# A change to a kernel

A Trainium2 kernel in Tile. Each change is traced through the code before it is run; then its result is given, and at the end why.

## The inputs

From the reference program:

~~~python
D_MODEL = 1024
BATCH = 1
SEQ = 128
DEPTH = 2
DEC_BATCH = 1
DEC_SEQ = 1024
PAST_LEN = 128
GRID_W = 64
N_EVEN = (DEPTH + 1) // 2
N_ODD = DEPTH // 2
HEAD_DIM = 64
ATTN_WIDTH = D_MODEL // 2
N_Q_HEADS = ATTN_WIDTH // HEAD_DIM
N_KV_HEADS = N_Q_HEADS // 4
Q_PER_KV = N_Q_HEADS // N_KV_HEADS
KV_WIDTH = N_KV_HEADS * HEAD_DIM
CONV_WIDTH = D_MODEL - ATTN_WIDTH
WINDOW = 128
BLOCK = 128
ROPE_BASE = 10000.0
ROPE_FREQS = HEAD_DIM // 4
ATTN_SCALE = HEAD_DIM ** -0.5
NEG = -1e30
POOL_WIDTH = D_MODEL
POOL_SIZES = (2, 4, 8, 16)
N_POOL_GROUPS = len(POOL_SIZES)
POOL_GROUP = POOL_WIDTH // N_POOL_GROUPS
EPS = 1e-6
EVEN_SIZES = (CONV_WIDTH, CONV_WIDTH, CONV_WIDTH, CONV_WIDTH, ATTN_WIDTH, KV_WIDTH, KV_WIDTH, ATTN_WIDTH)
EVEN_IN = sum(EVEN_SIZES)
EVEN_SPLITS = tuple(int(s) for s in np.cumsum(EVEN_SIZES)[:-1])
ODD_IN = 2 * POOL_WIDTH
kernel_name = "hybrid_diffusion_prefix_conv_swa_pool_step"
_first_inputs = setup_inputs
_narrow_inputs = setup_inputs
~~~

The reference program's inputs, by name, type and shape:

~~~text
x_prompt: float32 [1, 128, 1024]
x_sample: float32 [1, 1024, 1024]
cache_k: float32 [1, 1, 128, 2, 64]
cache_v: float32 [1, 1, 128, 2, 64]
c: float32 [1, 1024]
c_ctx: float32 [1024]
ada_w_e: float32 [1, 1024, 3072]
ada_b_e: float32 [1, 3072]
norm_g_e: float32 [1, 1024]
w_in_e: float32 [1, 1024, 3328]
conv_w: float32 [1, 3, 512]
conv_b: float32 [1, 512]
q_norm_g: float32 [1, 64]
k_norm_g: float32 [1, 64]
sink: float32 [1, 8]
w_out_e: float32 [1, 1024, 1024]
ada_w_o: float32 [1, 1024, 3072]
ada_b_o: float32 [1, 3072]
norm_g_o: float32 [1, 1024]
w_in_o: float32 [1, 1024, 2048]
pool_w: float32 [1, 4, 256, 256]
pool_scale: float32 [1, 1024]
w_out_o: float32 [1, 1024, 1024]
~~~

## The kernel

This version passes the check below. Parts that the changes do not touch are left out, as marked.

~~~python
from contextlib import ExitStack
import numpy as np
import concourse.bass as bass
import concourse.tile as tile
from concourse import mybir
from concourse._compat import with_exitstack
F32 = mybir.dt.float32
F32R = mybir.dt.float32r
AF = mybir.ActivationFunctionType
ALU = mybir.AluOpType
AX = mybir.AxisListType
PSUM = bass.MemoryType.PSUM
DRAM = bass.MemoryType.DRAM
P = 128
D = 1024
KT = D // P
NT = 9
CH = 384
NCH = 3
TOK = NT * P
# ... lines 21 to 23 left out
R_BE, R_GE, R_BO, R_GO, R_CW, R_CB, R_PS, R_END = 0, 24, 32, 56, 64, 76, 80, 88
U0, U1, UW = 8, 152, 1184
def f32(ap):
    return ap.bitcast(F32)
class Clock:
    def __init__(self):
        self.t, self.q, self.every = 0, {}, []
    def later(self, k, fn):
        self.q.setdefault(self.t + k, []).append(fn)
    def at(self, t, fn):
        self.q.setdefault(t, []).append(fn)
    def tick(self):
        self.t += 1
        for fn in self.q.pop(self.t, ()):
            fn()
        for fn in self.every:
            fn(self.t)
    def drain(self):
        while self.q:
            self.tick()
@with_exitstack
def trunk(ctx, tc, i, o):
    nc = tc.nc
    ctx.enter_context(tc.manual_schedule())
    S = ctx.enter_context(tc.tile_pool(name="S", bufs=1))
    ps = ctx.enter_context(tc.tile_pool(name="ps", bufs=1, space=PSUM))
    dram = ctx.enter_context(tc.tile_pool(name="dram", bufs=1, space=DRAM))
    V, A, T, G, Q = nc.vector, nc.scalar, nc.tensor, nc.gpsimd, nc.sync
    ck = Clock()
    later, tick = ck.later, ck.tick
    def acc(n=512):
        return ps.tile([P, n], F32, tag="acc", bufs=2, name="acc")
    def ptr(shape, dt=F32):
        return ps.tile(shape, dt, tag="tr", bufs=3, name="tr")
    def psc(n=512):
        return ps.tile([P, n], F32, tag="sc", bufs=2, name="sc")
    def po():
        return ps.tile([P, 512], F32, tag="o", bufs=1, name="po")
    def tt():
        return S.tile([P, 1024], F32, tag="t", bufs=2, name="t")
    def raw():
        return S.tile([P, 1024], F32, tag="raw", bufs=2, name="raw")
    def half_tile():
        return S.tile([P, 512], F32, tag="sg", bufs=2, name="sg")
    def wide():
        return S.tile([P, TOK], F32, tag="wide", bufs=1, name="wide")
    def split(hi, lo, src, eng=V):
        A.copy(hi, src)
        eng.tensor_tensor(out=lo, in0=src, in1=f32(hi), op=ALU.subtract)
    ident = S.tile([P, P], F32, name="ident")
# ... lines 74 to 78 left out
    Lp = tc.tile_pool(name="L0", bufs=1, side="left")
    L = Lp.__enter__()
    rows = L.tile([P, P], F32, name="rows")
    crow = L.tile([16, P], F32, name="crow")
    colT = S.tile([P, R_END], F32, name="colT")
    bp1 = L.tile([P, 8], F32, name="bp1")
# ... lines 85 to 89 left out
    c4 = L.tile([P, KT, 4], F32R, name="c4")
    ss = S.tile([P, 16], F32, name="ss")
    rstd = S.tile([P, 16], F32, name="rstd")
    sh_e = L.tile([P, KT, 2], F32, name="sh_e")
    s1_e = L.tile([P, KT, 2], F32, name="s1_e")
# ... lines 95 to 99 left out
    def load_rows(dst, r0, src):
        Q.dma_start(out=dst[r0:r0 + src.shape[0], :], in_=src)
    def vec(name):
        return i[name].rearrange("a (k p) -> (a k) p", p=P)
    load_rows(crow, 0, i["c_ctx"].rearrange("(k p) -> k p", p=P))
    load_rows(crow, 8, vec("c"))
    Q.dma_start(out=ident, in_=i["k_ident"])
    xs_dram, xp_dram = i["x_sample"][0], i["x_prompt"][0]
    def x_rows(src_p, src_s, t):
        return src_p if t == 0 else src_s[(t - 1) * P:t * P, :]
    def rsqrt(r, sq, scale, n, eng=G):
        m = S.tile([P, 10], F32, tag="nm_", bufs=2, name="nm_")[:, :n]
        eng.tensor_scalar(out=m, in0=sq, scalar1=scale, scalar2=EPS, op0=ALU.mult, op1=ALU.add)
        A.activation(r, sq, AF.Sqrt, scale=scale, bias=epsc)
        V.reciprocal(out=r, in_=r)
        eng.tensor_tensor(out=m, in0=m, in1=r, op=ALU.mult)
        eng.tensor_tensor(out=m, in0=m, in1=r, op=ALU.mult)
        eng.tensor_scalar(out=m, in0=m, scalar1=-0.5, scalar2=1.5, op0=ALU.mult, op1=ALU.add)
        eng.tensor_tensor(out=r, in0=r, in1=m, op=ALU.mult)
    def preload(fn):
        A.activation(ss[:, 15:16], epsc, fn)
    class Stream:
        def __init__(self, srcs):
            self.srcs, self.n_f, self.n_s, self.raws, self.w = srcs, 0, 0, {}, {}
            self.limit = len(srcs)
        def fetch(self, upto):
            while self.n_f < min(upto, self.limit):
                r = raw()
                src = self.srcs[self.n_f]
                v = r.rearrange("p (a b) -> p a b", a=src.shape[1])
# ... lines 130 to 141 stand in the diff
                self.w[self.n_s] = (wh, wl)
                self.n_s += 1
                self.fetch(self.n_s + 2)
        def start(self, k):
            self.split(k + 1)
            return self.w.pop(k)
    def wsrc(w, c0, n=P):
        return w[:, c0:c0 + n].rearrange("(k p) c -> p k c", p=P)
    def mm3(p, kt, lh, ll, rh, rl, first, last):
        T.matmul(p, lh, rh, start=first, stop=False)
        T.matmul(p, lh, rl, start=False, stop=False)
        T.matmul(p, ll, rh, start=False, stop=last)
    def zchunk(w, c, hh, hl, done):
        wh, wl = w
        p = acc(CH)
        sl = slice(c * CH, (c + 1) * CH)
        for kt in range(KT):
            mm3(p, kt, wh[:, kt, :], wl[:, kt, :], hh[:, kt, sl], hl[:, kt, sl], kt == 0, kt == KT - 1)
            if kt == KT - 1:
                later(2, lambda: done(c, p))
            if kt % 2 == 1:
                tick()
    def ztile(st, job, hh, hl, done, chunks=range(NCH)):
        w = st.start(job)
        later(3, lambda: st.split(job + 2))
        for c in chunks:
            zchunk(w, c, hh, hl, done)
    win = i["w_in_e"][0]
    C_BG, C_CG, C_XS, C_GA, C_Q, C_GB = 0, 512, 1024, 1536, 2048, 2816
    even_jobs = [("cg", 0), ("xs", 0), ("bg", 0)] + [("ga", j) for j in range(4)]
    even_jobs += [(part, j) for j in range(1, 4) for part in ("bg", "cg", "xs")] + [("gb", j) for j in range(4)]
    c0_of = {"bg": C_BG, "cg": C_CG, "xs": C_XS, "ga": C_GA, "gb": C_GB}
    st_e = Stream([wsrc(win, c0_of[part] + j * P) for part, j in even_jobs])
    X0 = S.tile([P, 4, 1024], F32, tag="y", bufs=2, name="X0")
    X1 = S.tile([P, 4, 1024], F32, tag="y", bufs=2, name="X1")
    X8 = tt()
    xt = [X0[:, k] for k in range(4)] + [X1[:, k] for k in range(4)] + [X8]
    hh = S.tile([P, KT, TOK], F32R, tag="hh", bufs=1, name="hh")
    hl = S.tile([P, KT, TOK], F32R, tag="hl", bufs=1, name="hl")
# ... lines 181 to 195 stand in the diff
    load_rows(rows, R_GO, vec("norm_g_o"))
# ... lines 197 to 208 stand in the diff
    preload(AF.Sqrt)
    V.tensor_copy(identr, ident)
    V.tensor_copy(c4[:, :, 0:2], sc2.rearrange("p a k -> p k a"))
    V.tensor_tensor(out=c4[:, :, 2:4], in0=sc2.rearrange("p a k -> p k a"), in1=f32(c4[:, :, 0:2]), op=ALU.subtract)
    def small_cols():
        pr = po()
# ... lines 215 to 319 stand in the diff
    Q.dma_start(out=gains[:, 0, :], in_=i["q_norm_g"].to_broadcast([P, 64]))
    Q.dma_start(out=gains[:, 1, :], in_=i["k_norm_g"].to_broadcast([P, 64]))
    Q.dma_start(out=sinkb, in_=i["sink"].to_broadcast([P, 8]))
    V.tensor_scalar(out=nsink, in0=sinkb, scalar1=-1.0, scalar2=None, op0=ALU.mult)
    class AdaSums:
        def __init__(self, groups, get, bufs, get_s, rows=1):
            self.get, self.bufs, self.get_s, self.rows, self.loads, self.steps, self.aw = get, bufs, get_s, rows, [], [], {}
            for n, (src, third, half, bias, dst) in enumerate(groups):
                c0 = third * D + half * 512
                for kt in range(KT):
                    if kt % rows == 0:
                        self.loads.append((n, kt, src[kt * P:(kt + rows) * P, c0:c0 + 512].rearrange("(r p) c -> p r c", p=P)))
                    self.steps.append(lambda n=n, kt=kt: self.accum(n, kt))
                if bias is not None:
                    bias = bias[0:1, third * D + half * 512:third * D + half * 512 + 512]
                fin = lambda cond, half=half, dst=dst: self.fin(cond, half, dst)
                self.steps += [lambda bias=bias: (self.bias(bias), self.prep(0)), lambda: None, lambda: None,
                               lambda fin=fin: (fin(0), self.prep(1)), lambda: None, lambda: None, lambda fin=fin: fin(1)]
            self.n_l = 0
        def fetch(self, upto):
            while self.n_l < min(upto, len(self.loads)):
                n, kt, src = self.loads[self.n_l]
                w = self.get().rearrange("p (r c) -> p r c", c=512)
                Q.dma_start(out=w, in_=src)
                for r in range(self.rows):
                    self.aw[n, kt + r] = w[:, r]
                self.n_l += 1
        def accum(self, n, kt):
            self.fetch((n * KT + kt) // self.rows + 1)
            w = self.aw.pop((n, kt))
            if kt == 0:
                self.p = [psc(), psc()]
            for cond in range(2):
                c = sc2[:, cond, kt:kt + 1]
                if kt == 0:
                    V.tensor_scalar(out=self.p[cond], in0=w, scalar1=c, scalar2=None, op0=ALU.mult)
                else:
                    V.scalar_tensor_tensor(out=self.p[cond], in0=w, scalar=c, in1=self.p[cond], op0=ALU.mult, op1=ALU.add)
            self.fetch((n * KT + kt + 1) // self.rows + self.bufs)
        def bias(self, src):
            self.b = None
            if src is not None:
                self.b = half_tile()
                Q.dma_start(out=self.b[:1, :], in_=src)
        def prep(self, cond):
            self.s = self.get_s()
            split(self.s[:, 0, :], self.s[:, 1, :], self.p[cond])
        def fin(self, cond, half, dst):
            p = ptr([P, 512])
            for k in range(2):
                T.matmul(p[:2, :], onesr, self.s[:, k, :], start=(k == 0), stop=(k == 1))
            r = half_tile()
            if self.b is None:
                A.copy(r[:1, :], p[:1, :])
            else:
                V.tensor_tensor(out=r[:1, :], in0=p[:1, :], in1=self.b[:1, :], op=ALU.add)
            Q.dma_start(out=dst[cond:cond + 1, half * 512:(half + 1) * 512], in_=r[:1, :])
        def hold(self):
            self.bufs = 0
        def move(self, get, bufs):
            self.get = get
# ... lines 381 to 384 left out
        def pump(self):
            if self.steps:
                self.steps.pop(0)()
    sums = {k: dram.tile([2, D], F32, name="sum_" + k) for k in ("gate_e", "sh", "sc", "gate_o")}
    Lp = tc.tile_pool(name="L1", bufs=1, side="left")
    L = Lp.__enter__()
    Ap = tc.tile_pool(name="A1", bufs=1, side="right")
    ada_pool = Ap.__enter__()
    Rp = tc.tile_pool(name="R1", bufs=1, side="right")
    R = Rp.__enter__()
    def aw_in(pool, bufs):
        return lambda: pool.tile([P, 512], F32, tag="aw", bufs=bufs, name="aw")
    ada = AdaSums([(wae, 2, h, i["ada_b_e"], sums["gate_e"]) for h in range(2)]
                  + [(i["ada_w_o"][0], th, h, None, sums[k]) for th, k in ((0, "sh"), (1, "sc")) for h in range(2)],
                  aw_in(ada_pool, 2), 2, lambda: ada_pool.tile([P, 2, 512], F32R, tag="as", bufs=1, name="as"))
    wq_h = R.tile([P, KT, 512], F32R, name="wq_h")
    wq_l = R.tile([P, KT, 512], F32R, name="wq_l")
    wkv_h = L.tile([P, KT, 256], F32R, name="wkv_h")
    wkv_l = L.tile([P, KT, 256], F32R, name="wkv_l")
    L1 = tc.tile_pool(name="L1w", bufs=1, side="left")
    ada.move(aw_in(L1.__enter__(), 5), 5)
    yc = S.tile([P, 4, TOK], F32, tag="y", bufs=2, name="yc")
    qo = S.tile([P, NT, 4, P], F32, tag="y", bufs=2, name="qo")
    def load_cols(src, dst_h, dst_l, k0, nk, wait):
        r = tt()
# ... lines 410 to 452 stand in the diff
            A.activation(sg, sg if batched else z, AF.Silu)
            V.tensor_tensor(out=y, in0=y, in1=sg.rearrange("p (a b) -> p a b", b=P), op=ALU.mult)
        if not batched:
            fin(y, half_tile()[:, :CH])
            return
        if c == 0:
            cv["p"] = wide()
        p = cv["p"]
        A.copy(p[:, cs_(c)], z)
        if c == NCH - 1:
            later(1, lambda: fin(qo[:, :, ft, :], p))
    conv_parts = {"cg": conv_cg, "xs": conv_xs, "bg": conv_bg, "ga": conv_ga}
    def even_tile(n, batched=False):
        part, j = even_jobs[n]
        if part == "gb":
# ... lines 468 to 476 stand in the diff
    ck.every.append(pump_ada)
# ... lines 478 to 492 stand in the diff
    Lk = L1.__enter__()
    kn = Lk.tile([P, NT, P], F32, name="kn")
    vn = Lk.tile([P, NT, P], F32, name="vn")
    box = {}
    def load_rope():
        box["rope"] = S.tile([P, 2, NB, 64], F32, tag="wide", bufs=1, name="rope")
        Q.dma_start(out=box["rope"], in_=i["k_rope"])
    later(4, load_rope)
    def heads(ap):
        return ap.rearrange("p (h d) -> p h d", d=64)
    def qkv_tile(t):
        pq, pk = acc(), ptr([P, 256])
        sl = slice(t * P, (t + 1) * P)
        s10 = S.tile([P, 10], F32, tag="s10", bufs=2, name="s10")
        r10 = S.tile([P, 10], F32, tag="r10", bufs=2, name="r10")
        qn = Lk.tile([P, 640], F32, tag="qn", bufs=1, name="qn")
        q3 = heads(qn)
        qdst = qo[:, t].rearrange("p a b -> p (a b)")
        def e0():
            box["sq"] = tt()
            A.activation(box["sq"][:, 0:512], pq, AF.Square)
            V.tensor_tensor(out=q3[:, 0:8], in0=heads(pq), in1=gains[:, 0:1, :].to_broadcast([P, 8, 64]), op=ALU.mult)
        def e1():
            sq = box["sq"]
            A.activation(sq[:, 512:640], pk[:, 0:128], AF.Square)
            V.tensor_tensor(out=q3[:, 8:10], in0=heads(pk[:, 0:128]), in1=gains[:, 1:2, :].to_broadcast([P, 2, 64]), op=ALU.mult)
            A.copy(vn[:, t, :], pk[:, 128:256])
            V.reduce_sum(s10, heads(sq[:, :640]), axis=AX.X)
            rsqrt(r10, s10, 1.0 / 64, 10)
        def e2():
# ... lines 523 to 525 left out
            t2 = tt()
# ... lines 527 to 530 left out
            for f in range(2):
                V.tensor_tensor(out=r5[:, :, :, f, :], in0=q5[:, :, :, 1 - f, :], in1=sn[:, :, f, :].unsqueeze(1).to_broadcast([P, 10, 2, 16]), op=ALU.mult)
            V.tensor_tensor(out=q3, in0=q3, in1=rope[:, 0, t - 1, :].unsqueeze(1).to_broadcast([P, 10, 64]), op=ALU.mult)
            V.tensor_tensor(out=t2[:, :640], in0=qn, in1=t2[:, :640], op=ALU.add)
            box.setdefault("n", []).append(heads(t2[:, :640]))
        def e3():
            n = box["n"].pop(0)
            if t >= NT - 2:
                kdst = heads(kn[:, t, :]).unsqueeze(2) if t < NT - 1 else kds[2][:, 3]
                e = kdst.shape[2]
                V.tensor_tensor(out=heads(qdst), in0=n[:, 0:8], in1=r10[:, 0:8].unsqueeze(2).to_broadcast([P, 8, 64]), op=ALU.mult)
                V.tensor_tensor(out=kdst, in0=n[:, 8:10].unsqueeze(2).to_broadcast([P, 2, e, 64]),
                                in1=r10[:, 8:10].unsqueeze(2).unsqueeze(3).to_broadcast([P, 2, e, 64]), op=ALU.mult)
            for h in range(10 if t < NT - 2 else 0):
                dst = qdst[:, h * 64:(h + 1) * 64] if h < 8 else kn[:, t, (h - 8) * 64:(h - 7) * 64]
                A.activation(dst, n[:, h, :], AF.Copy, scale=r10[:, h:h + 1])
            if t == 0:
                Q.dma_start(out=o["new_cache_k"][0, 0].rearrange("t h d -> t (h d)"), in_=kn[:, 0, :])
                Q.dma_start(out=o["new_cache_v"][0, 0].rearrange("t h d -> t (h d)"), in_=vn[:, 0, :])
            if t in KD_AT:
                KD_AT[t]()
        for kt in range(KT):
            mm3(pq, kt, hh[:, kt, sl], hl[:, kt, sl], wq_h[:, kt, :], wq_l[:, kt, :], kt == 0, kt == KT - 1)
            if kt % 2 == 1:
                if kt == KT - 1:
                    later(2, e0)
                tick()
        for kt in range(KT):
            mm3(pk, kt, hh[:, kt, sl], hl[:, kt, sl], wkv_h[:, kt, :], wkv_l[:, kt, :], kt == 0, kt == KT - 1)
            if kt % 4 == 3:
# ... lines 561 to 564 left out
                tick()
    kds = []
    def kd_tile(get, srcs):
        kd = get().rearrange("p (b g e d) -> p b g e d", g=2, e=2, d=64)
        for b, src in srcs:
            for g in range(2):
                for e in range(2):
                    Q.dma_start(out=kd[:, b:b + src.shape[1], g, e, :], in_=src[:, :, g * 64:(g + 1) * 64])
        kds.append(kd)
    KD_AT = {0: lambda: kd_tile(half_tile, ((0, kn[:, 0:1, :]), (1, i["cache_k"][0].rearrange("b t h d -> t b (h d)")))),
# ... lines 575 to 581 left out
    def odd_cols():
        for n, key in enumerate(("sh", "sc")):
            for cond in range(2):
                Q.dma_start(out=cols_o[:, n, cond, :], in_=sums[key][cond].rearrange("(k p) -> p k", p=P))
    def odd_mod():
        sv, cvw = (cols_o[:, n].rearrange("p a k -> p k a") for n in range(2))
        bc = lambda r: colT[:, r:r + 8].unsqueeze(2).to_broadcast([P, KT, 2])
        V.tensor_tensor(out=sh_o, in0=sv, in1=bc(R_BO), op=ALU.add)
        V.tensor_tensor(out=s1_o, in0=cvw, in1=bc(R_BO + 8), op=ALU.add)
        V.scalar_tensor_tensor(out=s1_o, in0=s1_o, scalar=1.0, in1=bc(R_GO), op0=ALU.add, op1=ALU.mult)
# ... lines 592 to 599 left out
    kvc = half_tile()
    vc = kvc[:, 0:128]
    Q.dma_start(out=vc, in_=i["cache_v"][0, 0].rearrange("t h d -> t (h d)"))
# ... lines 603 to 605 left out
    def cols(s, c0):
        return kT[s][:, :, c0 * P:(c0 + 1) * P]
    def v_split(v0, nb, src):
        dst = vt[:, :, v0:v0 + nb]
        split(dst[:, :, :, 0, :], dst[:, :, :, 1, :], src.rearrange("p b (g d) -> p g b d", g=2))
    def kv_ends():
        p = ptr([P, 2, 2, P])
        for b in range(2):
            for g in range(2):
                T.transpose(p[:, b, g, :], kds[0][:, b, g].rearrange("p a b -> p (a b)"), ident)
        def place():
            split(cols(0, P_POS), cols(1, P_POS), p[:, 0])
            split(cols(0, C_POS[0]), cols(1, C_POS[0]), p[:, 1])
            for c in C_POS[1:]:
                A.copy(cols(0, c), f32(cols(0, C_POS[0])))
                V.tensor_copy(cols(1, c), f32(cols(1, C_POS[0])))
            v_split(9, 1, vn[:, 0:1, :])
            v_split(8, 1, vc.unsqueeze(1))
        later(1, place)
    def kv_half(half, g):
        p = ptr([P, 4, P])
        for b in range(4):
            T.transpose(p[:, b, :], kds[1 + half][:, b, g].rearrange("p a b -> p (a b)"), ident)
        def place():
            dst = [k[:, g, 6 * half * P:6 * (half + 1) * P].rearrange("p (a b) -> p a b", a=2)[:, :, 0:2 * P] for k in kT]
            split(*dst, p.rearrange("p (a c) b -> p a (c b)", a=2))
# ... lines 632 to 637 left out
    at = {}
    def segs(t):
# ... lines 640 to 646 left out
        c0 = col_of(n - 1)
        order = [8 if c in C_POS else c - c // 3 for c in range(c0, c0 + 4)]
        return c0, 4, order, 128
# ... lines 650 to 657 left out
    def att_qd(u):
# ... lines 659 to 661 left out
        split(qd[:, :, 0, :], qd[:, :, 1, :], src, G)
    def att_qT(u):
        p = ptr([P, 4, P], F32R)
        for h in range(4):
            T.transpose(p[:, h, :], ab["qd"][:, units.index(u) % 2, h].rearrange("p a b -> p (a b)"), identr)
        at[u, "pq"] = p
    def att_qc(u):
        qT = ab["qT"][:, units.index(u) % 2, :]
        A.copy(qT, f32(at.pop((u, "pq")).rearrange("p a b -> p (a b)")))
# ... lines 671 to 673 left out
    def att_sc(u, hs):
        t, g = u
        c0, n = segs(t)[:2]
        for h in hs:
            p = psc()
            for s in range(2):
                T.matmul(p[:, :n * P], at[u, "qT"][:, h * P:(h + 1) * P], kT[s][:, g, c0 * P:(c0 + n) * P], start=(s == 0), stop=(s == 1))
            at[u, "ps", h] = p
    def att_max(u, hs):
# ... lines 683 to 685 left out
        for h in hs:
            s = L.tile([P, 512], F32, tag="s", bufs=10, name="s")
            at[u, "s", h] = s
            V.tensor_tensor_reduce(out=s[:, :nk], in0=at.pop((u, "ps", h))[:, :nk], in1=mask[:, m0:m0 + nk],
                                   op0=ALU.add, op1=ALU.max, scale=1.0, scalar=-3e38, accum_out=at[u, "mx"][:, h:h + 1])
        hsl, gs = slice(hs[0], hs[-1] + 1), slice(4 * g + hs[0], 4 * g + hs[-1] + 1)
        V.scalar_tensor_tensor(out=at[u, "nm"][:, hsl], in0=at[u, "mx"][:, hsl], scalar=-0.125, in1=nsink[:, gs], op0=ALU.mult, op1=ALU.min)
    def att_exp(u, hs):
        nk = nkeys(u) * P
        for h in hs:
            s = at[u, "s", h][:, :nk]
            A.activation(s, s, AF.Exp, scale=0.125, bias=at[u, "nm"][:, h:h + 1], accum_out=at[u, "dn"][:, h:h + 1])
    def att_es(u):
        g = u[1]
        V.tensor_tensor(out=at[u, "es"], in0=at[u, "nm"], in1=sinkb[:, 4 * g:4 * g + 4], op=ALU.add)
    def att_ee(u):
        A.activation(at[u, "es"], at[u, "es"], AF.Exp)
    def att_den(u):
        V.tensor_tensor(out=at[u, "dn"], in0=at[u, "dn"], in1=at[u, "es"], op=ALU.add)
        V.reciprocal(out=at[u, "dn"], in_=at[u, "dn"])
    def att_p(u):
        nk = nkeys(u) * P
        for h in range(4):
            s = at[u, "s", h][:, :nk]
            G.tensor_scalar(out=s, in0=s, scalar1=at[u, "dn"][:, h:h + 1], scalar2=0.0, op0=ALU.mult, op1=ALU.add)
    def att_pT(u, kk):
        p = ptr([P, 4, P])
        for h in range(4):
            T.transpose(p[:, h, :], at[u, "s", h][:, kk * P:(kk + 1) * P], ident)
        at[u, "pp", kk] = p
    def att_pc(u, kk):
        pT = L.tile([P, 2, 512], F32R, tag="pT", bufs=3, name="pT")
        split(pT[:, 0, :], pT[:, 1, :], at.pop((u, "pp", kk)).rearrange("p a b -> p (a b)"))
        at[u, "pT", kk] = pT
    def att_av(u, kk):
        n = nkeys(u)
        if kk == 0:
            at[u, "o"] = po()
        v = vt[:, u[1], blocks(u)[kk]].rearrange("p a b -> p (a b)")
        pT = at.pop((u, "pT", kk))
        for s in range(2):
            T.matmul(at[u, "o"], v, pT[:, s, :], start=(kk == 0 and s == 0), stop=(kk == n - 1 and s == 1))
    def att_out(u):
        t, g = u
        tmp = L.tile([P, 2, P], F32, tag="om", bufs=1, name="om")
        p4 = at.pop((u, "o")).rearrange("p (f e q) -> p f e q", f=2, e=2)
        dst = qo[:, t, 2 * g:2 * g + 2, :]
        A.copy(tmp[0:64], p4[64:128, :, 0, :])
        A.copy(tmp[64:128], p4[0:64, :, 1, :])
        V.tensor_tensor(out=dst[0:64], in0=p4[0:64, :, 0, :], in1=tmp[0:64], op=ALU.add)
        V.tensor_tensor(out=dst[64:128], in0=p4[64:128, :, 1, :], in1=tmp[64:128], op=ALU.add)
    def plan_unit(u, t0):
        at_ = lambda k, f, *a: ck.at(t0 + k, lambda: f(u, *a))
# ... lines 739 to 752 left out
        for kk in range(n):
            at_(15 + kk, att_pT, kk)
            at_(16 + kk, att_pc, kk)
            at_(18 + kk, att_av, kk)
        at_(18 + n, att_out)
    def swap_L():
        nonlocal Lp, L
        L1.__exit__(None, None, None)
        Lp.__exit__(None, None, None)
        Lp = tc.tile_pool(name="L2", bufs=1, side="left")
        L = Lp.__enter__()
        att_bufs()
    t0 = ck.t + 10
    ck.at(t0, swap_L)
    def no_limit():
        st_e.limit = len(even_jobs)
        st_e.fetch(9)
    later(4, no_limit)
    later(7, lambda: st_e.split(9, 2))
    period = (9 * 12 + 14 - 26) / (len(units) - 1) - 0.4
    for n, u in enumerate(units):
        plan_unit(u, t0 + 1 + int(n * period))
# ... lines 775 to 777 left out
    def swap_pools(name):
        nonlocal Lp, Rp, L, R
        Lp.__exit__(None, None, None)
        Rp.__exit__(None, None, None)
        Lp = tc.tile_pool(name="L" + name, bufs=1, side="left")
        L = Lp.__enter__()
# ... lines 784 to 786 left out
    def plan_wo(src, t0, gap, wait, name):
        def open_():
            swap_pools(name)
            for half, pool in enumerate((L, R)):
                wo[half] = (pool.tile([P, KT, 512], F32R, name=f"woh{half}"), pool.tile([P, KT, 512], F32R, name=f"wol{half}"))
        ck.at(t0, open_)
        for n in range(8):
            half, k = divmod(n, 4)
            ck.at(t0 + gap * n, lambda half=half, k=k: load_cols(src[:, half * 512:(half + 1) * 512], *wo[half], 2 * k, 2, wait))
    def ysplit(parts):
        yh = S.tile([P, KT, P], F32R, tag="hi", bufs=2, name="yh")
        yl = S.tile([P, KT, P], F32R, tag="lo", bufs=2, name="yl")
        for k, src in enumerate(parts):
            split(yh[:, 4 * k:4 * k + 4, :], yl[:, 4 * k:4 * k + 4, :], src)
        return yh, yl
    def load_gate(cond, key, dst):
        Q.dma_start(out=dst, in_=sums[key][cond:cond + 1, :].to_broadcast([P, D]))
    def out_phase(src_x, parts, gates, after, tail=None):
        def load_x(t):
            x = raw()
            Q.dma_start(out=x, in_=src_x(t))
            return x
        nxt = [load_x(0), ysplit(parts(0))]
        for t in range(NT):
            x, (yh, yl) = nxt
            gate = gates[0 if t == 0 else 1]
            def prefetch(t=t):
                nxt[:] = [load_x(t + 1), ysplit(parts(t + 1))]
            if t + 1 < NT:
                later(4, prefetch)
            elif tail:
                later(4, tail)
            for c0, n in ((0, 512), (512, 512)) if tail or t + 1 < NT else ((0, 512), (512, 256), (768, 256)):
                p = acc(n)
                hs = slice(c0, c0 + n)
                def evac(p=p, hs=hs, x=x, gate=gate, t=t):
                    tm = half_tile()[:, :hs.stop - hs.start]
                    V.tensor_tensor(out=tm, in0=p, in1=gate[:, hs], op=ALU.mult)
                    V.tensor_tensor(out=x[:, hs], in0=x[:, hs], in1=tm, op=ALU.add)
                    after(t, hs, x)
                half, ws = c0 // 512, slice(c0 % 512, c0 % 512 + n)
                for kt in range(KT):
                    mm3(p, kt, yh[:, kt, :], yl[:, kt, :], wo[half][0][:, kt, ws], wo[half][1][:, kt, ws], kt == 0, kt == KT - 1)
                    if kt == KT - 1:
                        later(2, evac)
                    if kt % 2 == 1:
                        tick()
# ... lines 834 to 836 left out
    gate_p, gate_s = tt(), S.tile([P, D], F32, tag="wide", bufs=1, name="gate_s")
    load_gate(0, "gate_e", gate_p)
    load_gate(1, "gate_e", gate_s)
    y1d = dram.tile([TOK, D], F32, name="y1d")
    hh2 = S.tile([P, KT, TOK], F32R, tag="hh", bufs=1, name="hh2")
    hl2 = S.tile([P, KT, TOK], F32R, tag="hl", bufs=1, name="hl2")
    def even_after(t, hs, x):
        if hs.stop < D:
            return
        cond = 0 if t == 0 else 1
        sl = slice(t * P, (t + 1) * P)
        st = {}
        def norm():
            Q.dma_start(out=y1d[sl, :], in_=x)
            xn = tt()
            A.activation(xn, x, AF.Square, accum_out=ss[:, t:t + 1])
            rsqrt(rstd[:, t:t + 1], ss[:, t:t + 1], 1.0 / D, 1, V)
            V.tensor_scalar(out=xn, in0=x, scalar1=rstd[:, t:t + 1], scalar2=None, op0=ALU.mult)
            st["xn"] = xn
        def trans(q):
            p = ptr([P, 4, P])
            for k in range(4):
                T.transpose(p[:, k, :], st["xn"][:, (4 * q + k) * P:(4 * q + k + 1) * P], ident)
            st[q] = p
        def mod(q):
            if q == 0:
                st["h"] = tt()
            for k in range(4):
                kt = 4 * q + k
                A.activation(st["h"][:, kt * P:(kt + 1) * P], st[q][:, k, :], AF.Identity,
                             scale=s1_o[:, kt, cond:cond + 1], bias=sh_o[:, kt, cond:cond + 1])
        def fin():
            hv = st["h"].rearrange("p (k t) -> p k t", t=P)
            V.tensor_copy(hh2[:, :, sl], hv)
            V.tensor_tensor(out=hl2[:, :, sl], in0=hv, in1=f32(hh2[:, :, sl]), op=ALU.subtract)
# ... lines 872 to 878 left out
    order = list(range(KT - 1, -1, -1))
    st_o = Stream([wsrc(wio, k * P) for k in order] + [wsrc(wio, D + k * P) for k in order])
    st_o.limit = 1
    later(5, lambda: preload(AF.Sqrt))
    def st_o_first():
        st_o.fetch(1)
        later(3, lambda: st_o.split(1, 2))
    out_phase(lambda t: x_rows(xp_dram, xs_dram, t), lambda t: (yc[:, :, t * P:(t + 1) * P], qo[:, t]), (gate_p, gate_s), even_after, st_o_first)
    swap_pools("4")
    ada = AdaSums([(i["ada_w_o"][0], 2, h, i["ada_b_o"], sums["gate_o"]) for h in range(2)], tt, 1,
                  lambda: S.tile([P, 2, 512], F32R, tag="wide", bufs=1, name="as"), 2)
# ... lines 890 to 892 left out
        for lo, hi in ((0, U0), (U0 + P, U1), (U1 + D, UW)):
            V.memset(u[:, lo:hi], 0.0)
    dts, pws = {}, {}
    def pool_w_load(gi):
        r = tt()[:, :512].rearrange("p (a b) -> p a b", a=2)
        Q.dma_start(out=r, in_=i["pool_w"][0, gi].rearrange("(k p) c -> p k c", p=P))
        def fin():
            wh = L.tile([P, 2, 256], F32R, tag="pmh", bufs=2, name="pmh")
            wl = L.tile([P, 2, 256], F32R, tag="pml", bufs=2, name="pml")
# ... lines 902 to 904 left out
    def pool_chain(k):
# ... lines 906 to 910 left out
        def add(step):
# ... lines 912 to 947 left out
    def pool_mix(gi):
        wh, wl = pws.pop(gi)
        dd = [dts.pop(2 * gi + e) for e in range(2)]
        for ct in range(2):
            ft = 2 * gi + ct
            cs = slice(ct * P, (ct + 1) * P)
            for c in range(NCH):
                sl = slice(c * CH, (c + 1) * CH)
# ... lines 956 to 961 left out
    def g_done(k, c, z):
        sg = half_tile()[:, :CH]
        A.activation(sg, z, AF.Silu)
        y = zT[k // 4][:, k % 4, c * CH:(c + 1) * CH]
        V.tensor_tensor(out=y, in0=y, in1=sg, op=ALU.mult)
# ... lines 967 to 990 left out
        later(3, lambda n=n: st_o.split(n + 2))
# ... lines 992 to 1007 left out
    gate_p, gate_s = tt(), S.tile([P, D], F32, tag="wide", bufs=1, name="gate_s")
# ... lines 1009 to 1011 left out
        Q.dma_start(out=x_rows(o["y_prompt"][0], o["y_sample"][0], t)[:, hs], in_=x[:, hs])
# ... lines 1013 to 1020 left out
def _tables():
# ... lines 1022 to 1029 left out
    row, col = (tok // 64).astype(f), (tok % 64).astype(f)
# ... lines 1031 to 1055 left out
    for name, shape in _OUTS:
# ... lines 1057 to 1061 left out
~~~

## The check

Each version is built for the chip and then run in the instruction-level simulator with its race detector on. The run must end, and the outputs must be finite and agree with the reference within bounds. A version can fail by a data race, a semaphore race, a deadlock, NaN or inf, wrong values, a read of memory that it has not written, or a refusal by the build. The simulator fills memory that was never written with NaN and refuses most reads of bytes that still belong to an earlier tile. Tile gives a tile its slot at its first write; tiles of one tag take their slots in the order in which the code first writes them, while other ready work may be reordered; a deadlock over slots is found when the kernel is built.

## Change 1, to the kernel above

~~~diff
--- before.py
+++ after.py
@@ -130,12 +130,13 @@
                 Q.dma_start(out=v, in_=src)
                 self.raws[self.n_f] = v
                 self.n_f += 1
-        def split(self, upto, pieces=1):
+        def split(self, upto, pieces=1, home=None):
             while self.n_s < min(upto, self.limit):
                 self.fetch(self.n_s + 1)
                 r = self.raws.pop(self.n_s)
-                wh = S.tile(list(r.shape), F32R, tag="hi", bufs=2, name="wh")
-                wl = S.tile(list(r.shape), F32R, tag="lo", bufs=2, name="wl")
+                pool, th, tl = home or (S, "hi", "lo")
+                wh = pool.tile(list(r.shape), F32R, tag=th, bufs=2, name="wh")
+                wl = pool.tile(list(r.shape), F32R, tag=tl, bufs=2, name="wl")
                 n = KT // pieces
                 for k in range(0, KT, n):
                     split(wh[:, k:k + n], wl[:, k:k + n], r[:, k:k + n], G)
@@ -181,15 +182,14 @@
     wae = i["ada_w_e"][0]
     araw = {}
     def ada_load(kt):
-        a = L.tile([P, KT, 2, P], F32, tag="ar", bufs=3, name="ar")
-        for third in range(2):
-            c0 = third * D + kt * P
-            Q.dma_start(out=a[:, :, third, :], in_=wae[:, c0:c0 + P].rearrange("(k p) c -> p k c", p=P))
-        araw[kt] = a
+        araw[kt] = L.tile([P, 2 * D], F32, tag="ar", bufs=3, name="ar")
+        Q.dma_start(out=araw[kt], in_=wae[kt * P:(kt + 1) * P, 0:2 * D])
     def x_load(c):
         for t in range(3 * c, 3 * c + 3):
             Q.dma_start(out=xt[t], in_=x_rows(xp_dram, xs_dram, t))
+    ada_load(0)
     x_load(0)
+    ada_load(1)
     load_rows(rows, R_BE, vec("ada_b_e"))
     load_rows(rows, R_GE, vec("norm_g_e"))
     load_rows(rows, R_BO, vec("ada_b_o"))
@@ -197,12 +197,7 @@
     load_rows(rows, R_CW, i["conv_w"].rearrange("a w (k p) -> (a w k) p", p=P))
     load_rows(rows, R_CB, vec("conv_b"))
     load_rows(rows, R_PS, vec("pool_scale"))
-    ada_load(0)
-    x_load(1)
-    x_load(2)
-    ada_load(1)
     ada_load(2)
-    st_e.fetch(1)
     pc = po()
     T.transpose(pc[:, :16], crow, ident[:16, :16])
     A.activation(sc2.rearrange("p a k -> p (a k)"), pc[:, :16], AF.Silu)
@@ -215,105 +210,146 @@
         T.transpose(pr[:, :R_END], rows[:R_END, :], ident[:R_END, :R_END])
         V.tensor_copy(colT, pr[:, :R_END])
         V.tensor_scalar(out=bp1, in0=colT[:, R_BE + 8:R_BE + 16], scalar1=1.0, scalar2=None, op0=ALU.add)
-    def rms_in(c):
+    junk = tt()
+    def square(t):
+        A.activation(junk, xt[t], AF.Square, accum_out=ss[:, t:t + 1])
+    def normed(c):
         t0 = 3 * c
-        for t in range(t0, t0 + 3):
-            A.activation(hl[:, KT - 1, :1024], xt[t], AF.Square, accum_out=ss[:, t:t + 1])
         rsqrt(rstd[:, t0:t0 + 3], ss[:, t0:t0 + 3], 1.0 / D, 3, V)
         for t in range(t0, t0 + 3):
             V.tensor_scalar(out=xt[t], in0=xt[t], scalar1=rstd[:, t:t + 1], scalar2=0.0, op0=ALU.mult, op1=ALU.add)
-    ah, al, rw, hts, cols = {}, {}, {}, {}, {}
-    def ada_hi(kt):
-        ah[kt] = L.tile([P, KT, 256], F32R, tag="ah", bufs=2, name="ah")
-        A.copy(ah[kt], araw[kt].rearrange("p k a c -> p k (a c)"))
-    def ada_lo(kt):
-        al[kt] = L.tile([P, KT, 256], F32R, tag="al", bufs=2, name="al")
-        r = araw.pop(kt).rearrange("p k a c -> p k (a c)")
-        for eng, ks in ((V, slice(0, 4)), (G, slice(4, KT))):
-            eng.tensor_tensor(out=al[kt][:, ks], in0=r[:, ks], in1=f32(ah[kt][:, ks]), op=ALU.subtract)
-    w0 = None
-    a0 = [acc(CH), acc(CH), psc(CH)]
-    def rows_mm(kt):
-        p = po()
-        h_, l_ = ah.pop(kt), al.pop(kt)
-        for n, w in enumerate((h_, l_)):
-            for kk in range(KT):
-                T.matmul(p[:4, :256], c4[:, kk, :], w[:, kk, :], start=(n == 0 and kk == 0), stop=(n == 1 and kk == KT - 1))
-        r = L.tile([4, 256], F32, tag="row", bufs=1, name="row")
-        V.tensor_copy(r, p[:4, :256])
-        rw[kt] = r
-    def cols_mm(kt):
-        r = rw.pop(kt)
-        p = psc(8)
-        for third in range(2):
-            T.transpose(p[:, 4 * third:4 * third + 4], r[:, third * P:(third + 1) * P], ident[:4, :4])
-        m = L.tile([P, 2, 2], F32, tag="m", bufs=2, name="m")
-        V.reduce_sum(m, p.rearrange("p (a h c) -> p a c h", a=2, h=2), axis=AX.X)
-        V.tensor_scalar(out=sh_e[:, kt, :], in0=m[:, 0, :], scalar1=colT[:, R_BE + kt:R_BE + kt + 1], scalar2=None, op0=ALU.add)
-        V.tensor_scalar(out=s1_e[:, kt, :], in0=m[:, 1, :], scalar1=bp1[:, kt:kt + 1], scalar2=colT[:, R_GE + kt:R_GE + kt + 1], op0=ALU.add, op1=ALU.mult)
+    ah, al = {}, {}
+    def ada_split(kt):
+        r = araw.pop(kt)
+        ah[kt] = L.tile([P, 2 * D], F32R, tag="ah", bufs=2, name="ah")
+        al[kt] = L.tile([P, 2 * D], F32R, tag="al", bufs=2, name="al")
+        parts = ((0, 896, G), (896, 2 * D, V)) if kt < KT - 1 else ((0, 512, V), (512, 1024, G), (1024, 1536, V), (1536, 2 * D, V))
+        for a, b, eng in parts:
+            split(ah[kt][:, a:b], al[kt][:, a:b], r[:, a:b], eng)
+    pa = [acc(), acc(), psc(), psc()]
+    def ada_mm(kt):
+        for n, w in enumerate((ah.pop(kt), al.pop(kt))):
+            for c in range(4):
+                T.matmul(pa[c][:4, :], c4[:, kt, :], w[:, c * 512:(c + 1) * 512], start=(kt == 0 and n == 0), stop=(kt == KT - 1 and n == 1))
+    def ada_cols():
+        r = L.tile([4, 2 * D], F32, tag="ar", bufs=3, name="row")
+        for c in range(4):
+            dst = r[:, c * 512:(c + 1) * 512]
+            if c % 2:
+                V.tensor_copy(dst, pa[c][:4, :])
+            else:
+                A.copy(dst, pa[c][:4, :])
+        p = po()[:, :4 * 2 * KT]
+        for k in range(2 * KT):
+            T.transpose(p[:, 4 * k:4 * k + 4], r[:, k * P:(k + 1) * P], ident[:4, :4])
+        m = L.tile([P, 2 * KT, 2], F32, name="m")
+        bc = lambda ap: ap.unsqueeze(2).to_broadcast([P, KT, 2])
+        V.reduce_sum(m, p.rearrange("p (k h c) -> p k c h", h=2, c=2), axis=AX.X)
+        V.tensor_tensor(out=s1_e, in0=m[:, KT:], in1=bc(bp1), op=ALU.add)
+        V.tensor_tensor(out=s1_e, in0=s1_e, in1=bc(colT[:, R_GE:R_GE + 8]), op=ALU.mult)
+        V.tensor_tensor(out=sh_e, in0=m[:, :KT], in1=bc(colT[:, R_BE:R_BE + 8]), op=ALU.add)
     xps = {}
-    def x_T(kt):
-        for c in range(NCH):
-            p = ptr([P, 3, P])
-            for k in range(3):
-                T.transpose(p[:, k, :], xt[3 * c + k][:, kt * P:(kt + 1) * P], ident)
-            xps[kt, c] = p.rearrange("p a b -> p (a b)")
-    def modulate(kt):
-        ht = L.tile([P, TOK], F32, tag="ht", bufs=2, name="ht")
-        for c in range(NCH):
-            p = xps.pop((kt, c))
-            for lo, hi, cond in (((0, P, 0), (P, CH, 1)) if c == 0 else ((0, CH, 1),)):
-                A.activation(ht[:, c * CH + lo:c * CH + hi], p[:, lo:hi], AF.Identity,
-                             scale=s1_e[:, kt, cond:cond + 1], bias=sh_e[:, kt, cond:cond + 1])
-        hts[kt] = ht
-    def h_split(kt, pieces=1):
-        ht = hts.pop(kt)
-        w = TOK // pieces
-        for c in range(pieces):
-            cs = slice(c * w, (c + 1) * w)
-            V.tensor_copy(hh[:, kt, cs], ht[:, cs])
-            V.tensor_tensor(out=hl[:, kt, cs], in0=ht[:, cs], in1=f32(hh[:, kt, cs]), op=ALU.subtract)
-    def z0(kt):
-        wh, wl = w0
-        for c in range(NCH):
+    def x_T(c, kt):
+        p = ptr([P, 3, P])
+        for k in range(3):
+            T.transpose(p[:, k, :], xt[3 * c + k][:, kt * P:(kt + 1) * P], ident)
+        xps[c, kt] = p.rearrange("p a b -> p (a b)")
+    def modulate(c, kt):
+        p = xps.pop((c, kt))
+        ht = L.tile([P, CH], F32, tag="ht", bufs=3, name="ht")
+        for lo, hi, cond in (((0, P, 0), (P, CH, 1)) if c == 0 else ((0, CH, 1),)):
+            s_, b_ = s1_e[:, kt, cond:cond + 1], sh_e[:, kt, cond:cond + 1]
+            A.activation(hh[:, kt, c * CH + lo:c * CH + hi], p[:, lo:hi], AF.Identity, scale=s_, bias=b_)
+            V.tensor_scalar(out=ht[:, lo:hi], in0=p[:, lo:hi], scalar1=s_, scalar2=b_, op0=ALU.mult, op1=ALU.add)
+        cs = slice(c * CH, (c + 1) * CH)
+        (G if kt % 2 else V).tensor_tensor(out=hl[:, kt, cs], in0=ht, in1=f32(hh[:, kt, cs]), op=ALU.subtract)
+    ada_split(0)
+    ada_load(3)
+    small_cols()
+    for t in range(3):
+        square(t)
+    normed(0)
+    for kt in range(KT):
+        if kt + 1 < KT:
+            ada_split(kt + 1)
+        if kt + 4 < KT:
+            ada_load(kt + 4)
+        elif kt + 4 == KT:
+            st_e.fetch(2)
+            x_load(1)
+            x_load(2)
+        ada_mm(kt)
+    order_0 = [(c, kt) for c in range(NCH) for kt in range(KT)]
+    for n in range(3):
+        x_T(*order_0[n])
+    st_e.split(1, home=(L, "ah", "al"))
+    w01 = [st_e.start(0)]
+    ada_cols()
+    a0 = {}
+    def first_done(c):
+        for n, fn in enumerate((conv_cg, conv_xs)):
+            fn(0, c, a0[c][n])
+    def first_tiles():
+        for n in range(3):
+            modulate(*order_0[n])
+        w01.append(st_e.start(1))
+        for n, (c, kt) in enumerate(order_0):
+            if kt == 0:
+                get = psc if c == 1 else acc
+                a0[c] = [get(CH), get(CH)]
             sl = slice(c * CH, (c + 1) * CH)
-            mm3(a0[c], kt, wh[:, kt, :], wl[:, kt, :], hh[:, kt, sl], hl[:, kt, sl], kt == 0, kt == KT - 1)
-    rms_in(0)
-    small_cols()
-    ada_hi(0)
-    ada_lo(0)
-    rms_in(1)
-    rows_mm(0)
-    cols_mm(0)
-    rms_in(2)
-    ada_hi(1)
-    ada_lo(1)
-    ada_load(3)
-    for k in range(KT + 1):
-        if k == 0:
-            x_T(k)
-            modulate(k)
-        if k + 2 < KT:
-            ada_hi(k + 2)
-        if k + 1 < KT:
-            rows_mm(k + 1)
-            if k + 4 < KT:
-                ada_load(k + 4)
-        if 0 < k < KT:
-            x_T(k)
-            modulate(k)
-        if k + 1 < KT:
-            cols_mm(k + 1)
-        if k + 2 < KT:
-            ada_lo(k + 2)
-        if k == 0:
-            w0 = st_e.start(0)
-        else:
-            z0(k - 1)
-        if k < KT:
-            h_split(k, 1 if k < KT - 1 else NCH)
-        if k == KT - 3:
-            st_e.split(2)
+            for z, (wh, wl) in zip(a0[c], w01):
+                mm3(z, kt, wh[:, kt, :], wl[:, kt, :], hh[:, kt, sl], hl[:, kt, sl], kt == 0, kt == KT - 1)
+            if kt == KT - 1:
+                later(2, lambda c=c: first_done(c))
+            if n in (0, 1, 2, 6, 7, 8):
+                square(3 + n if n < 3 else n)
+            if n in (2, 8):
+                normed(1 if n == 2 else 2)
+            if n + 3 < len(order_0):
+                x_T(*order_0[n + 3])
+                modulate(*order_0[n + 3])
+            if n == 14:
+                st_e.split(3)
+            tick()
+    cv = {}
+    def cs_(c):
+        return slice(c * CH, (c + 1) * CH)
+    def conv_cg(j, c, z):
+        if c == 0:
+            cv["p"] = wide()
+        A.copy(cv["p"][:, cs_(c)], z)
+    def conv_piece(j, c):
+        p, y = cv["p"], yc[:, j, :]
+        w0_, w1_, w2_ = (colT[:, R_CW + 4 * k + j:R_CW + 4 * k + j + 1] for k in range(3))
+        lo, hi = c * CH, (c + 1) * CH
+        d = y[:, lo:hi] if j == 0 else half_tile()[:, :CH]
+        A.activation(d, p[:, lo:hi], AF.Identity, scale=w1_, bias=colT[:, R_CB + j:R_CB + j + 1])
+        def taps():
+            for s0, s1 in ((0, P), (P, TOK)):
+                for k, w in ((-1, w0_), (1, w2_)):
+                    a, b = max(lo, s0, s0 - k), min(hi, s1, s1 - k)
+                    if a < b:
+                        V.scalar_tensor_tensor(out=d[:, a - lo:b - lo], in0=p[:, a + k:b + k], scalar=w, in1=d[:, a - lo:b - lo], op0=ALU.mult, op1=ALU.add)
+            if j > 0:
+                V.tensor_tensor(out=y[:, lo:hi], in0=y[:, lo:hi], in1=d, op=ALU.mult)
+        later(1, taps)
+    def conv_xs(j, c, z):
+        p = cv["p"]
+        V.tensor_tensor(out=p[:, cs_(c)], in0=z, in1=p[:, cs_(c)], op=ALU.mult)
+        if c == NCH - 1:
+            for k in range(NCH):
+                later(1 + (3 if j < 3 else 1) * k, lambda k=k: conv_piece(j, k))
+    def conv_bg(j, c, z):
+        V.tensor_tensor(out=yc[:, j, cs_(c)], in0=z, in1=yc[:, j, cs_(c)], op=ALU.mult)
+    def conv_ga(j, c, z):
+        if j > 0:
+            A.activation(yc[:, j, cs_(c)], z, AF.Silu)
+            return
+        sg = half_tile()[:, :CH]
+        A.activation(sg, z, AF.Silu)
+        V.tensor_tensor(out=yc[:, j, cs_(c)], in0=yc[:, j, cs_(c)], in1=sg, op=ALU.mult)
+    first_tiles()
     Lp.__exit__(None, None, None)
     Q.dma_start(out=mask, in_=i["k_mask"])
     Q.dma_start(out=ptab, in_=i["k_ptab"])
@@ -410,43 +446,6 @@
         v = r.rearrange("p (a b) -> p a b", a=nk)
         Q.dma_start(out=v, in_=src[k0 * P:(k0 + nk) * P, :].rearrange("(k p) c -> p k c", p=P))
         later(wait, lambda: split(dst_h[:, k0:k0 + nk, :], dst_l[:, k0:k0 + nk, :], v, G))
-    cv = {}
-    def cs_(c):
-        return slice(c * CH, (c + 1) * CH)
-    def conv_cg(j, c, z):
-        if c == 0:
-            cv["p"] = wide()
-        A.copy(cv["p"][:, cs_(c)], z)
-    def conv_piece(j, c):
-        p, y = cv["p"], yc[:, j, :]
-        w0_, w1_, w2_ = (colT[:, R_CW + 4 * k + j:R_CW + 4 * k + j + 1] for k in range(3))
-        lo, hi = c * CH, (c + 1) * CH
-        d = y[:, lo:hi] if j == 0 else half_tile()[:, :CH]
-        A.activation(d, p[:, lo:hi], AF.Identity, scale=w1_, bias=colT[:, R_CB + j:R_CB + j + 1])
-        def taps():
-            for s0, s1 in ((0, P), (P, TOK)):
-                for k, w in ((-1, w0_), (1, w2_)):
-                    a, b = max(lo, s0, s0 - k), min(hi, s1, s1 - k)
-                    if a < b:
-                        V.scalar_tensor_tensor(out=d[:, a - lo:b - lo], in0=p[:, a + k:b + k], scalar=w, in1=d[:, a - lo:b - lo], op0=ALU.mult, op1=ALU.add)
-            if j > 0:
-                V.tensor_tensor(out=y[:, lo:hi], in0=y[:, lo:hi], in1=d, op=ALU.mult)
-        later(1, taps)
-    def conv_xs(j, c, z):
-        p = cv["p"]
-        V.tensor_tensor(out=p[:, cs_(c)], in0=z, in1=p[:, cs_(c)], op=ALU.mult)
-        if c == NCH - 1:
-            for k in range(NCH):
-                later(1 + (3 if j < 3 else 1) * k, lambda k=k: conv_piece(j, k))
-    def conv_bg(j, c, z):
-        V.tensor_tensor(out=yc[:, j, cs_(c)], in0=z, in1=yc[:, j, cs_(c)], op=ALU.mult)
-    def conv_ga(j, c, z):
-        if j > 0:
-            A.activation(yc[:, j, cs_(c)], z, AF.Silu)
-            return
-        sg = half_tile()[:, :CH]
-        A.activation(sg, z, AF.Silu)
-        V.tensor_tensor(out=yc[:, j, cs_(c)], in0=yc[:, j, cs_(c)], in1=sg, op=ALU.mult)
     def out_gate(ft, c, z, batched):
         y = qo[:, 3 * c:3 * c + 3, ft, :]
         def fin(y, sg):
@@ -468,9 +467,7 @@
             ztile(st_e, n, hh, hl, lambda c, z: out_gate(j, c, z, batched))
         else:
             ztile(st_e, n, hh, hl, lambda c, z: conv_parts[part](j, c, z))
-    for c in range(NCH):
-        later(1, lambda c=c: conv_cg(0, c, a0[c]))
-    pace = [3, (1, 2)]
+    pace = [6, (0, 1, 2, 3, 4)]
     def pump_ada(t):
         if t % pace[0] in pace[1]:
             ada.pump()
@@ -478,15 +475,13 @@
     qkv_loads = [(win[:, C_Q:C_Q + 512], wq_h, wq_l, 2 * k, 2) for k in range(4)]
     qkv_loads += [(win[:, C_Q + 512:C_Q + 768], wkv_h, wkv_l, 4 * k, 4) for k in range(2)]
     for n, a in enumerate(qkv_loads):
-        later(24 + 7 * n, lambda a=a: load_cols(*a, 7))
+        later(12 + 7 * n, lambda a=a: load_cols(*a, 7))
     st_e.limit = 8
-    for n in range(1, 7):
-        if n == 2:
-            pace[:] = [5, (0, 1, 2, 3)]
+    for n in range(2, 7):
         if n == 6:
             later(8, ada.hold)
         even_tile(n)
-    pace[:] = [2, (1,)]
+    pace[:] = [3, (1, 2)]
     ada.move(aw_in(ada_pool, 2), 2)
     L1.__exit__(None, None, None)
     L1 = tc.tile_pool(name="L1k", bufs=1, side="left")
~~~

### Trace

1. The diff, hunk by hunk.
   - `Stream.split` gains `home`, a pool with two tags; the default stays S "hi"/"lo".
   - `ada_load` now brings 128 rows by 2048 columns into tag "ar" (8 KiB, bufs 3). Loads are reordered, and the early `x_load(1)`, `x_load(2)` and `st_e.fetch(1)` go.
   - The prologue is rewritten: `junk` (tag "t"), `pa` in four PSUM banks, `ada_cols` through `po`, `x_T`/`modulate` per (c, kt), and `first_tiles`, which runs jobs 0 and 1 together and ticks 24 times.
   - The conv functions move up unchanged.
   - The three `later(1, … conv_cg …)` calls go, the ada pace changes, qkv loads start at 12 instead of 24, and the tile loop starts at 2.

2. Ada operands. `T.matmul(pa[c][:4, :], c4[:, kt, :], w[:, c * 512:(c + 1) * 512], …)`: K is 128 rows of k-tile kt, M is 4, N is 512 fp32, one bank. Each of the four groups owns its bank, with start only at kt=0, n=0 and stop at kt=7, n=1. The Trainium skill's PSUM page says `first_mm` clears the bits of its whole bank on the quadrants written; with one group per bank, nothing else is cleared. Banks: acc 2, tr 3, sc 2, o 1, eight as before.

3. Is the column result the same? Rows of `pa` are (h, c): c4 columns 0:2 are the high parts and 2:4 the low. Transpose k puts four columns at `4k`, and `"p (k h c) -> p k c h"` with a sum over X gives m[P,16,2]. k 0..7 is the shift, 8..15 the scale. `s1_e = (m + bp1) * g` and `sh_e = m + b` match the removed formulas. `rows` is fully loaded before `small_cols`, and `small_cols` writes `colT` and `bp1` before `ada_cols` reads them.

4. Slots of "ar", "ah", "al". Loads 0, 1, 2 fill "ar". `ada_load(3)` follows `ada_split(0)`; at kt=0, `ada_split(1)` precedes `ada_load(4)`; at kt=3, `ada_split(4)` precedes `ada_load(7)`. `row` comes after all splits and takes a freed slot. For "ah", `ada_split(kt+1)` comes before `ada_mm(kt)`: two live, and the slot of kt−1 has already been read. Job 0 takes the slot of ah[6], whose matmuls are issued. Both column partitions cover 0..2048 without a gap.

5. Raw stream. `st_e.fetch(2)` at kt=4 fills both "raw" slots. `split(1)` consumes raw 0, then fetches number 2 into that slot. Job 1 goes to S "hi" by `st_e.start(1)`, job 2 by `split(3)` at n=14; job 3 is split three ticks into tile 2, after job 1's last matmul at n=23. Nothing waits on a later reader here.

6. X tiles. `square(t)` runs for t=3,4,5 at n=0,1,2, and `normed(1)` at n=2; the first `x_T(1, 0)` is at n=5. Squares 6,7,8 run at n=6,7,8, `normed(2)` at n=8, and the first `x_T(2, 0)` at n=13. X0[3] through X8 are loaded at kt=4, before any square reads them. `junk` and X8 take the two "t" slots; the next "t" tile comes 12 ticks after the 24, past their last readers.

7. "tr" has three slots. The first three `x_T` fill them; `modulate` 0..2 precede the loop; at n, `x_T(n+3)` takes the slot of n, already read. `ada_cols` uses `po`, not "tr", so no circle. In `modulate`, ACT and DVE read the same bank; within a tensor Tile's bank tracking serializes the two engines. GpSimd reads only `ht` and `hh`, both SBUF. hl = ht − hh absorbs the rounding difference between the engines.

8. Does the acc pair hang at the end? a0[0] is acc, a0[1] psc, a0[2] acc. c=0 finishes at n=7; `later(2)` fires in the tick of n=8, before a0[2] at n=16. c=1 likewise fires at n=16. For c=2, tile 2's first matmul is written in code before `first_done(2)`, with both acc slots held. The copy and multiply that free them read only finished sums and depend on no tile-2 matmul, so they are ready work for other engines. `zchunk`'s matmul merely waits for them.

9. Is `yc` defined when used? `conv_xs(0, 2, …)` fires at T0+1, where T0=24, and pieces at T0+2, 5, 8 with taps at 3, 6, 9. The assignment `yc = S.tile(…)` runs before any of those ticks. `conv_bg` runs at T0+5, 9, 13, after each matching tap. `wide` is first written in the tick at n=8; each chunk of cg precedes its xs multiply.

10. Closing L0. `Lp.__exit__` follows all `modulate` calls and the job-0 matmuls. What runs later reads PSUM, `wide`, `colT` and S tiles. L0 shrinks: "ht" falls from 2×4608 to 3×1536 bytes, `m` is 128 bytes, and "ah"/"al" stay at 8 KiB each. S gains no tag.

11. Ada sums. Pumps start at t=25; with t%6=5 excluded there are 46 by t=79, hold fires at 80, and 50 are done by 84. Step 46 is kt=0 of group 3, so loads up to index 29 are fetched; four more accumulations read 25..28, leaving one load from L1w when `ada.move` is called. Before, 52 pumps preceded the hold and indices 32..35 were left. How `move` treats a leftover stands in the unprinted lines after it; the case itself is not new and the count falls.

12. Does the tail still finish in time? After `ada.move`, 39 steps are left, which at 2/3 would take 58 ticks; before, 26 at 1/2 took 51. The sums reach DRAM relatively later, and their PSUM pair is freed later for attention. qkv loads: the last at 24+47, split seven later at 78, and `qkv_tile` starts at 84; before, 59+7=66 against 72. Same margin.

13. Weighing. The riskiest new access is tile 2's first accumulator while a0[2] holds both acc slots; `later(2, lambda c=c: first_done(c))`, whose readers need only completed matmuls, closes it. The leftover ada load at the pool switch rests partly on unprinted lines but is milder than before. No fault followed from the printed lines, so the forecast is that the version passes.

Verdict before the run: it passes the check (chance of passing: 80 in 100).

### Result

The version passed the check. It also gave the right result on a Trainium2 chip.

## Why change 1 passed

A near version deadlocked:

~~~text
DeadlockException: Deadlock detected!
Tile raw_611 (needed by I-612, InstDMACopy from kernel.py::130) is waiting for a slot of tag 'raw' (without tag= or offset=, a tile's tag is its name) of pool 'S' (bufs=2); all of that tag's slots are held by raw_299, raw_350.
Tile wh_607 (needed by I-609, InstTensorCopy from kernel.py::71) is waiting for a slot of tag 'hi' of pool 'S' (bufs=2); all of that tag's slots are held by wh_295, wh_346.
If the tiles on a line above must be live at the same time, raise bufs= for their tag or give some of them another tag.
  line 1051, in kernel: with tile.TileContext(nc) as tc:
~~~

From that version to this one:

~~~diff
--- before.py
+++ after.py
@@ -131,10 +131,11 @@
                 self.raws[self.n_f] = v
                 self.n_f += 1
-        def split(self, upto, pieces=1):
+        def split(self, upto, pieces=1, home=None):
             while self.n_s < min(upto, self.limit):
                 self.fetch(self.n_s + 1)
                 r = self.raws.pop(self.n_s)
-                wh = S.tile(list(r.shape), F32R, tag="hi", bufs=2, name="wh")
-                wl = S.tile(list(r.shape), F32R, tag="lo", bufs=2, name="wl")
+                pool, th, tl = home or (S, "hi", "lo")
+                wh = pool.tile(list(r.shape), F32R, tag=th, bufs=2, name="wh")
+                wl = pool.tile(list(r.shape), F32R, tag=tl, bufs=2, name="wl")
                 n = KT // pieces
                 for k in range(0, KT, n):
@@ -282,4 +283,5 @@
     for n in range(3):
         x_T(*order_0[n])
+    st_e.split(1, home=(L, "ah", "al"))
     w01 = [st_e.start(0)]
     ada_cols()
~~~

The easiest place to break is the third weight pair, which `if n == 14: st_e.split(3)` splits while `first_tiles` still has matmuls through n=23 to run on jobs 0 and 1.

In the near version both of those pairs lay in S. The message shows it: `wh_607` waits for "hi", held by `wh_295` and `wh_346`. Neither is released before the last matmul that reads it. `raw_611`, the fetch after job 2's split, waits for "raw", likely held by jobs 2 and 3; job 2's raw is freed only by the blocked split.

The message does not print how the cycle closes. Likely it closes on ScalarE: `A.copy(hi, src)` stands ahead of the `modulate` activations for entries 18 to 23, which the remaining matmuls need, and `ctx.enter_context(tc.manual_schedule())` holds ScalarE to the order of the code.

`st_e.split(1, home=(L, "ah", "al"))` prevents it. Job 0 goes to L, in the slot of `ah[6]`, whose matmuls are already issued. Job 1 takes the first slot of "hi" and of "lo", job 2 the second, so the copy at n=14 waits for no later matmul. Job 3 is split three ticks into the next tile, after n=23. The deciding rule, two slots per tag held until the last reader, comes from the code and the message.

The trace in hindsight. Steps 4 and 5 decided it: job 0 in the slot of `ah[6]`, job 1 then job 2 in S, job 3 after n=23. Step 5 did not say that without `home` the split at n=14 would be the third holder of a two-slot tag, and step 13 ranked the accumulators as riskier. The pass settles steps 8 and 11: the two held acc slots drain, and the one load left when `ada.move` is called does no harm. Step 11 rested in part on left-out lines of `AdaSums`.

To carry over. When two weight pairs are used side by side from a two-slot tag, check whether a third is split before their last matmul, and whether its copy precedes, on the same in-order engine, work which those matmuls need.
